# A change to a kernel

A Trainium2 kernel in raw Bass. Each change is traced through the code before it is run; then its result is given, and at the end why.

## The inputs

From the reference program:

~~~python
D_MODEL = 1024
BATCH = 1
SEQ = 2048
DEPTH = 1
DEC_BATCH = 8
DEC_SEQ = 16
PAST_LEN = 512
CHUNK = 64
D_MIX = D_MODEL
D_A = D_MIX // 2
G_A = 4
C_A = D_A // G_A
GMLP_BLOCK = 128
D_B = D_MIX - D_A
H_B = 4
DK = D_B // H_B
DV = DK
CONV_W = 4
D_QKV = 3 * D_B
DN_CHUNK = 64
D_FF = -(-8 * D_MODEL // (3 * 256)) * 256
D_IN = 2 * D_A + 4 * D_B + 2 * H_B
EPS = 1e-6
kernel_name = "hymba_gmlp_gated_deltanet_stream_step"
_drawn_inputs = setup_inputs
def setup_inputs(seed: int = 0) -> dict:
    key = jax.random.key(seed)
    ks = jax.random.split(key, 24)
    def nrm(k, shape, s):
        return jax.random.normal(k, shape, jnp.float32) * s
    dt = jnp.exp(jax.random.uniform(ks[7], (DEPTH, H_B), jnp.float32, math.log(1e-3), math.log(1e-1)))
    return {
        "x_prompt": nrm(ks[0], (BATCH, SEQ, D_MODEL), 1.0),
        "x_sample": nrm(ks[1], (DEC_BATCH, DEC_SEQ, D_MODEL), 1.0),
        "state_gdn": nrm(ks[2], (DEPTH, DEC_BATCH, H_B, DK, DV), 0.3),
        "state_conv": nrm(ks[3], (DEPTH, DEC_BATCH, CONV_W - 1, D_QKV), 1.0),
        "w_in": nrm(ks[4], (DEPTH, D_MODEL, D_IN), D_MODEL ** -0.5),
        "conv_w": nrm(ks[5], (DEPTH, CONV_W, D_QKV), CONV_W ** -0.5),
        "a_log": jnp.log(jax.random.uniform(ks[6], (DEPTH, H_B), jnp.float32, 1.0, 16.0)),
        "dt_bias": dt + jnp.log(-jnp.expm1(-dt)),
        "gdn_norm": 1.0 + nrm(ks[8], (DEPTH, DV), 0.05),
        "gmlp_ws": nrm(ks[9], (DEPTH, G_A, GMLP_BLOCK, GMLP_BLOCK), GMLP_BLOCK ** -0.5),
        "gmlp_bs": 1.0 + nrm(ks[10], (DEPTH, G_A, GMLP_BLOCK), 0.05),
        "gmlp_norm": 1.0 + nrm(ks[11], (DEPTH, D_A), 0.05),
        "w_o": nrm(ks[12], (DEPTH, D_MIX, D_MODEL), D_MIX ** -0.5),
        "norm1": 1.0 + nrm(ks[13], (DEPTH, D_MODEL), 0.05),
        "norm2": 1.0 + nrm(ks[14], (DEPTH, D_MODEL), 0.05),
        "w_gate": nrm(ks[15], (DEPTH, D_MODEL, D_FF), D_MODEL ** -0.5),
        "w_up": nrm(ks[16], (DEPTH, D_MODEL, D_FF), D_MODEL ** -0.5),
        "w_down": nrm(ks[17], (DEPTH, D_FF, D_MODEL), D_FF ** -0.5),
        "final_norm": 1.0 + nrm(ks[18], (D_MODEL,), 0.05),
    }
def setup_inputs(seed=0):
    import zlib
    import numpy as np
    out = dict(_drawn_inputs(seed))
    spreads = {}
    factors = {'gdn_norm': 3.014, 'gmlp_bs': 3.867}
    for name, (base, spread) in spreads.items():
        noise = np.random.default_rng([zlib.crc32(name.encode()), seed]).standard_normal(out[name].shape)
        drawn = base * np.exp(spread * noise) if base else spread * noise
        out[name] = __import__('jax').numpy.asarray(drawn.astype(out[name].dtype))
    for name, factor in factors.items():
        out[name] = (out[name] * factor).astype(out[name].dtype)
    return out
~~~

## The kernel

This version passes the check below. Parts that the changes do not touch are left out, as marked.

~~~python
import math
from contextlib import ExitStack
import concourse.bass as bass
from concourse import mybir
P = 128
D_MODEL = 1024
SEQ = 2048
DEC_BATCH, DEC_SEQ = 8, 16
CHUNK = 64
D_A = 512
G_A = 4
C_A = D_A // G_A
H_B = 4
# ... lines 14 to 17 left out
LEVELS = 7
LV_P = 6
# ... lines 20 to 24 left out
B_S, C_S, LV_S = DEC_BATCH, DEC_SEQ, 3
# ... lines 26 to 33 left out
def mix_setup(nc, ctx):
    def sb(name, shape, dt=F32):
        return ctx.enter_context(nc.sbuf_tensor(name, shape, dt))
    return dict(
        ident=sb("ident", [P, P]),
        ones=sb("ones", [P, P]),
        upto=sb("upto", [P, P]),
        after=sb("after", [P, P]),
        link=sb("link", [P, LEVELS, P]),
# ... lines 43 to 57 left out
MACRO = 4
# ... lines 59 to 63 left out
def prompt_buffers(region):
    KC = D_MODEL // P
    flat = region[:].rearrange("p c n -> p (c n)")
# ... lines 67 to 118 left out
def prompt_phase(nc, sh, region, a, a_s):
    TILES = a["x"].shape[0]
    KC = D_MODEL // P
    W = H_B * P
    NT = MACRO * P
    MACROS = TILES // MACRO
    LV = LV_P
    SMALL = 4
    NI = len(ORDER)
    SLOT = NI
    ITEMS = MACROS * NI
    DONE = TILES - MACRO
# ... lines 131 to 137 stand in the diff
    column["ba", 0] = w_dram.shape[2] - P
    def kind(n):
# ... lines 140 to 148 left out
        last = max(i for i in range(NI) if ORDER[i][0] in names and kind(i) == what)
        return 16 * sum(1 for i in range(j * NI + last + 1) if kind(i) == what and nth(i) % 2 == ring)
    with nc.cleanup_on_exit(), ExitStack() as ctx:
        def sb(name, shape, dt=F32):
# ... lines 153 to 158 stand in the diff
        hraw, wraw, cin, conv, plain, ba, xf, h = (
            bufs[x] for x in ("hraw", "wraw", "cin", "conv", "plain", "ba", "xf", "h"))
        rc, yT, lt, LXs, kq_eb, v_rows, k_dec = (bufs[x] for x in ("rc", "yT", "lt", "LX", "kq_eb", "v_rows", "k_dec"))
# ... lines 162 to 185 left out
        mt = sb("mt", [P, H_B, P])
        attn = sb("attn", [P, H_B, P])
# ... lines 188 to 193 stand in the diff
        sq_a = sb("sq_a", [P, G_A, P])
        sq_a_hi = sb("sq_a_hi", [P, G_A, P], F32R)
        sq_a_lo = sb("sq_a_lo", [P, G_A, P], F32R)
        sq_q = sb("sq_q", [P, H_B, P])
        sq_o = X
# ... lines 199 to 204 left out
        ws_in = X
        region_flat = region[:].rearrange("p c n -> p (c n)")
        w_s, at = [], 0
# ... lines 208 to 212 left out
        r_k, r_q = (rc_flat[:, H_B * B_S * P + i * W:H_B * B_S * P + (i + 1) * W].rearrange("p (h i) -> p h i", h=H_B)
# ... lines 214 to 241 left out
        gb = [bank(f"gb{i}") for i in range(5)]
        gs = bank("gs")
        heads = [x[:].rearrange("p (h i) -> p h i", h=H_B) for x in gb]
        ks_qs = [gb[i][:].rearrange("p (h a i) -> p h a i", a=2, i=P) for i in (2, 3)]
        ba_s = gb[2][:, 0:2 * H_B]
        o_views = [(slice(2 * i, 2 * i + 2), x[:, :, 1]) for i, x in enumerate(ks_qs)]
        tail_banks = [gb[0], gb[1], gs]
        gs_cols = gs[:].rearrange("p (t c) -> p t c", t=MACRO)
        gs_small = gs[:, 0:2 * MACRO * H_B].rearrange("p (a t h) -> p a t h", a=2, t=MACRO)
        names = """ahead_loaded set_loaded set_masks ws_turned ws_copied ws_ready masks_r
# ... lines 252 to 254 left out
            small_pe gates_ready g_upto_ready
            silu_ready z_ready u_ready va_turned va_ready
# ... lines 257 to 263 stand in the diff
            wo_loaded first_added second_added h2_ready""".split()
        s = {x: sem(x) for x in names}
# ... lines 266 to 293 left out
        def sample_left(eng):
# ... lines 295 to 297 left out
            eng.wait_ge(s["lx_zeroed"], 1)
# ... lines 299 to 302 left out
        def past(eng, semaphore, count):
            if count > 0:
                eng.wait_ge(semaphore, count)
        def levels(t, l):
            return t * LV + l + 1
        def halves(x, l, s_):
# ... lines 309 to 318 stand in the diff
            done = [0]
            def upto(t, stop):
                while done[0] < (t + MACRO) * SLOT + stop:
                    sample_step(done[0])
                    quarter(done[0] // 4, done[0] % 4)
                    done[0] += 1
# ... lines 325 to 329 left out
        def _(sp):
            def load_weights(n):
# ... lines 332 to 336 left out
                elif n < ITEMS:
# ... lines 338 to 340 left out
            def store_stream(n):
                j = n // NI
                x = STREAMS.index(ORDER[n % NI])
                dst = a["rec"][j * MACRO:(j + 1) * MACRO, :, x * P:(x + 1) * P].rearrange("t p i -> p t i")
                ring = nth(n) % 2
                if kind(n) == "conv":
                    sp.wait_ge(s["tapped"], CONV_W * (nth(n) + 1))
                    sp.dma_start(dst, conv[:, ring].rearrange("p (t i) -> p t i", t=MACRO)).then_inc(conv_stored[ring], 16)
                else:
                    sp.wait_ge(s["plain_ready"], nth(n) + 1)
                    sp.dma_start(dst, plain[:, ring].rearrange("p (t i) -> p t i", t=MACRO)).then_inc(plain_stored[ring], 16)
            def load_wo(half):
                sp.wait_ge(s["hT_lo_ready"], KC * (MACROS + half))
                sp.dma_start(hraw, wo_dram[:, :, half * HC:(half + 1) * HC]).then_inc(s["wo_loaded"], 16)
            def load_rows(n):
                m, ring = nth(n), nth(n) % 2
                if kind(n) == "first":
                    if m < 2:
                        sp.wait_ge(plain_stored[ring], stored_by(MACROS - 1, ("z",), "plain", ring))
# ... lines 360 to 362 left out
                else:
# ... lines 364 to 367 left out
                    else:
                        sp.wait_ge(conv_stored[ring], stored_by(MACROS - 1, ("k", "q", "v"), "conv", ring))
                        sp.wait_ge(conv_stored[1 - ring], stored_by(MACROS - 1, ("k", "q", "v"), "conv", 1 - ring))
# ... lines 371 to 503 left out
            for t in range(-MACRO, TILES):
                slot(t)
                if t == TILES - MACRO:
                    with nc.allow_non_contiguous_dma(reason="three rows of 1536 once"):
                        sp.wait_ge(s["halo_out"], 12 * MACROS)
                        for x, lo in (("k", D_B), ("q", 0), ("v", 2 * D_B)):
                            at = "kqv".index(x) * 4
                            for c in range(4):
                                dst = a["new_conv"][:, lo + c * P:lo + (c + 1) * P].rearrange("r p -> p r")
                                sp.dma_start(dst, halo[:, at + c]).then_inc(s["rows_stored"], 16)
                if t == TILES - 2:
                    sp.wait_ge(s["hT_lo_ready"], KC * len(FRESH))
                    for dst, src in a["ahead"]:
                        sp.dma_start(dst, src).then_inc(s["ahead_loaded"], 16)
# ... lines 518 to 529 left out
        def _(pool):
# ... lines 531 to 543 left out
            pool.engine_nop().then_inc(sample_pool, now("ident"))
# ... lines 545 to 557 left out
            for l in range(LEVELS):
                b = 1 << l
                v = sh["link"][:, l, :].rearrange("p (n s r) -> p n s r", s=2, r=b)[:, :, 1, :]
# ... lines 561 to 571 left out
            pool.memset(LXs[:, 0:LV_S], 0.0).then_inc(sample_pool, now("lx_zeroed"))
            pool.wait_ge(tails_stored, 16)
            for l in range(LV_S):
                pool.wait_ge(sample_dve, dve_of["mt"])
                if l >= 2:
                    pool.wait_ge(sample_pe, pe_of[f"lx{l - 2}"])
                pool.tensor_tensor(lt[:, l % 2], mt[:], over_heads(sh["link"][:, l + 1, :]), ALU.mult)\
# ... lines 579 to 585 stand in the diff
                act.preload_act_table_set("natural_log_exp_and_others")
            def split_weights(n):
                if n < ALL:
                    act.wait_ge(raw_loaded[n % 2], 16 * (n // 2 + 1))
                    past(act, s["item_done"], n - RING_W + 1)
                    act.activation(w_hi[:, n % RING_W], wraw[:, n % 2], ACT.Copy).then_inc(s["w_hi_ready"], 1)
            def split_h(j, part):
                if j < MACROS:
                    act.wait_ge(s["hraw_ready"], 2 * MACRO * (j + 1) - (1 if part < 2 else 0))
                else:
                    act.wait_ge(s["wo_loaded"], 16 * (j - MACROS + 1))
# ... lines 597 to 600 left out
                for k in (2 * part, 2 * part + 1):
                    act.activation(hT_hi[:, k], hraw[:, k], ACT.Copy).then_inc(s["hT_hi_ready"], 1)
            def keep_item(n):
                act.wait_ge(s["item_done"], n + 1)
                ring = nth(n) % 2
                if kind(n) == "conv":
                    past(act, s["tapped"], CONV_W * (nth(n) - 1))
                    past(act, s["halo_out"], nth(n) - 1)
                    act.activation(cin[:, ring, CONV_W - 1:CONV_W - 1 + NT], pr[n % 2][:], ACT.Copy).then_inc(s["kept"], 1)
                elif kind(n) == "ba":
                    past(act, s["ba_turned"], n // NI)
                    act.activation(ba, pr[n % 2][:], ACT.Copy).then_inc(s["ba_ready"], 1)
                else:
                    past(act, plain_stored[ring], 16 * (nth(n) // 2))
                    act.activation(plain[:, ring], pr[n % 2][:], ACT.Copy).then_inc(s["plain_ready"], 1)
# ... lines 616 to 628 left out
            def sample_front():
                act.wait_ge(sample_pool, pool_of["ident"])
                act.wait_ge(sample_x_loaded, 16)
                act.activation(h_s, xf_s, ACT.Square, accum_out=ssum[:]).then_inc(sample_act, now("squared"))
# ... lines 633 to 638 left out
            def sample_stream(j):
# ... lines 640 to 648 left out
                if j < 2:
                    act.wait_ge(sample_act, act_of[f"silu_{x}"])
                    act.activation(sq[j][:], act3[j][:], ACT.Square).then_inc(sample_act, now(f"sq_{x}"))
# ... lines 652 to 666 left out
            def sample_rsqrt(dst, src, product, ln, to, scale, bias=None):
                act.wait_ge(sample_pe, pe_of[product])
                act.activation(dst, src, ACT.Ln, bias=sh["eps"][:], scale=scale).then_inc(sample_act, now(ln))
                act.wait_ge(sample_act, act_of[ln])
                if bias is None:
                    act.activation(dst, dst, ACT.Exp, scale=-0.5).then_inc(sample_act, now(to))
                else:
                    act.activation(dst, dst, ACT.Exp, scale=-0.5, bias=bias).then_inc(sample_act, now(to))
            def sample_level(l):
                act.wait_ge(sample_pe, pe_of[f"lx{l}"])
                if l == 0:
                    act.wait_ge(sample_pool, pool_of["lx_zeroed"])
                act.activation(halves(LX[l], l, 0), half_bank(gb[0], l), ACT.Copy).then_inc(sample_act, now(f"lx{l}"))
            def sample_step(quarter_no):
# ... lines 681 to 688 left out
                if i == 5:
# ... lines 690 to 694 left out
                    act.activation(gates_s[:], gb[4][:, 0:gates_s.shape[1]], ACT.Exp).then_inc(sample_act, now("gates"))
# ... lines 696 to 700 left out
                if i == 16:
                    act.wait_ge(sample_dve, dve_of["ya"])
                    act.wait_ge(sample_dve, dve_of["kn"])
                    act.activation(sq_a[:], ya[:], ACT.Square).then_inc(sample_act, now("sq_a"))
# ... lines 705 to 711 left out
                if i == 31:
                    act.wait_ge(sample_pe, pe_of["rest_turned"])
                    act.activation(v_rows, heads[0], ACT.Copy).then_inc(sample_act, now("v_rows"))
# ... lines 715 to 719 left out
                if i == 37:
# ... lines 721 to 724 left out
                    last.then_inc(sample_act, now("sq_o"))
# ... lines 726 to 731 left out
            def front(m, rows, spare=None):
# ... lines 733 to 740 left out
                act.activation(junk_rows, rows[:], ACT.Square, accum_out=ssum[:]).then_inc(s["squared"], 1)
# ... lines 742 to 769 left out
            def rsqrt(src, count, ln_sem, ready, t, scale, bias):
                act.wait_ge(count, t + 1)
                act.activation(r[:], src, ACT.Ln, bias=bias, scale=scale).then_inc(ln_sem, 1)
# ... lines 773 to 781 left out
            def key_norms(t):
                act.wait_ge(s["k_turned"], t + 1)
                past(act, s["root_k_ready"], t)
                for h_ in range(H_B):
                    if h_ > 0:
                        act.wait_ge(s["ssk_ready"], t * H_B + h_)
                    act.activation(junk[:], heads[1][:, h_], ACT.Square, accum_out=k_norm[:, 0, h_:h_ + 1])\
# ... lines 789 to 795 left out
            def scaled_values(t):
                act.wait_ge(s["v_turned"], t + 1)
                act.wait_ge(s["root_k_ready"], t + 1)
                past(act, s["delta_pe"], t)
                for h_ in range(H_B):
                    last = act.activation(v_rows[:, h_], heads[0][:, h_], ACT.Copy, scale=k_norm[:, 3, h_:h_ + 1])
                last.then_inc(s["v_rows_ready"], 1)
            def query_squares(t):
                act.wait_ge(s["silu_ready"], t + 1)
                past(act, s["sso_pe"], t)
# ... lines 806 to 813 stand in the diff
                act.activation(sq_a[:], ya[:], ACT.Square).then_inc(s["sq_a_ready"], 1)
                act.activation(sq_a_hi[:], ya[:], ACT.Square).then_inc(s["sq_a_hi_ready"], 1)
            def scale_delta(t):
                act.wait_ge(s["delta_pe"], t + 1)
                past(act, s["s_pe"], t)
                for h_ in range(H_B):
                    last = act.activation(delta[:, h_], heads[1][:, h_], ACT.Copy, scale=beta_n[:, h_:h_ + 1])
# ... lines 821 to 829 stand in the diff
            def slot(t):
                j = (t + MACRO) // MACRO
# ... lines 832 to 837 left out
                if (t + MACRO) % MACRO == 1 and j < MACROS:
# ... lines 839 to 843 left out
                if t < 0 and (t + MACRO) % MACRO == 1 and j < MACROS:
# ... lines 845 to 912 left out
        def _(dve):
# ... lines 914 to 933 left out
            def conv_tap(n, i):
# ... lines 935 to 938 left out
                src = cin[:, ring, i:i + NT]
                if i == 0:
                    dve.wait_ge(s["halo_in"], m + 1)
                    past(dve, conv_stored[ring], 16 * (m // 2))
                    dve.tensor_scalar(conv[:, ring], src, w, None, ALU.mult).then_inc(s["tapped"], 1)
                else:
                    dve.wait_ge(s["tapped"], CONV_W * m + i)
                    dve.scalar_tensor_tensor(out=conv[:, ring], in0=src, scalar=w, in1=conv[:, ring], op0=ALU.mult,
                                             op1=ALU.add).then_inc(s["tapped"], 1)
# ... lines 948 to 968 left out
            def add_item(n):
                m, ring = nth(n), nth(n) % 2
                dve.wait_ge(s["item_done"], n + 1)
                if kind(n) == "first":
                    dve.wait_ge(half_loaded[ring], 16 * (m // 2 + 1))
                    dve.tensor_tensor(plain[:, ring], pr[n % 2][:], plain[:, ring], ALU.add).then_inc(s["first_added"], 1)
# ... lines 975 to 1019 left out
            def sample_tap(j, i):
# ... lines 1021 to 1027 left out
                for c in range(4):
                    o = conv_s[:, c].rearrange("p (b r) -> p b r", b=B_S)
                    src = cin_s[:, 4 * j + c, :, i:i + C_S]
# ... lines 1031 to 1036 left out
            def sample_gates():
                dve.wait_ge(sample_act, act_of["eb_raw"])
                dve.wait_ge(sample_pe, pe_of["ba"])
                dve.tensor_tensor(small_s[:, 1, :], ba_s[:, H_B:], sh["dt_bias"][:], ALU.add).then_inc(sample_dve, now("xa"))
# ... lines 1041 to 1043 left out
                dve.tensor_scalar(small_s[:, 5, :], small_s[:, 0, :], 1.0, None, ALU.add).then_inc(sample_dve, now("b1"))
# ... lines 1045 to 1047 left out
                dve.scalar_tensor_tensor(out=small_s[:, 6, :], in0=small_s[:, 1, :], scalar=0.0, in1=small_s[:, 4, :],
                                         op0=ALU.max, op1=ALU.add).then_inc(sample_dve, now("sp"))
# ... lines 1050 to 1064 left out
            def sample_keys():
                dve.wait_ge(sample_act, act_of["decay"])
                dve.tensor_tensor(decay[:], decay[:], over_heads(upto_s[:]), ALU.mult).then_inc(sample_dve, now("decay"))
# ... lines 1068 to 1075 left out
            def sample_products():
# ... lines 1077 to 1081 left out
                last.then_inc(sample_dve, now("mt"))
                dve.wait_ge(sample_dve, dve_of["mt"])
                dve.scalar_tensor_tensor(out=XT[:], in0=mt[:], scalar=-1.0, in1=over_heads(sh["link"][:, 0, :]),
                                         op0=ALU.mult, op1=ALU.mult).then_inc(sample_dve, now("xt_neg"))
                dve.wait_ge(sample_dve, dve_of["xt_neg"])
                dve.tensor_tensor(XT[:], XT[:], over_heads(sh["ident"][:]), ALU.add).then_inc(sample_dve, now("xt"))
                dve.wait_ge(sample_dve, dve_of["xt"])
                dve.transpose(flat(X[:]), flat(XT[:])).then_inc(sample_dve, now("x"))
# ... lines 1090 to 1096 left out
            def sample_level(l):
                dve.wait_ge(sample_pe, pe_of[f"xlx{l}"])
                dve.wait_ge(sample_dve, dve_of[f"x{l - 1}" if l else "x"])
                even = halves(X[:], l, 0)
                dve.tensor_tensor(even, even, half_bank(gb[1], l), ALU.subtract).then_inc(sample_dve, now(f"x{l}"))
                dve.wait_ge(sample_dve, dve_of[f"x{l}"])
                dve.transpose(flat(XT[:]), flat(X[:])).then_inc(sample_dve, now(f"xT{l}"))
# ... lines 1104 to 1122 left out
            def sample_step(quarter_no):
# ... lines 1124 to 1130 left out
                if i == 14:
                    dve.wait_ge(sample_pe, pe_of["sa"])
                    dve.tensor_tensor(ya[:], heads[3], bs_s[:], ALU.add).then_inc(sample_dve, now("ya_bias"))
# ... lines 1134 to 1175 left out
                    sample_state(2)
                if i == 52:
# ... lines 1178 to 1183 stand in the diff
                if m == TILES:
                    dve.wait_ge(s["h_turned"], 2 * m)
# ... lines 1186 to 1193 left out
                dve.tensor_scalar(to, rows[:], rstd[:, 0:1], None, ALU.mult).then_inc(s["h_ready"], 1)
            def h_columns(i, m):
# ... lines 1196 to 1198 left out
                dve.tensor_tensor(hraw[:, 4 * i:4 * i + 4, (m % MACRO) * P:(m % MACRO + 1) * P], turned_rows,
                                  sh["cols"][:, 4 * i:4 * i + 4].rearrange("p (c a) -> p c a", a=1)
                                  .to_broadcast([P, 4, P]), ALU.mult).then_inc(s["hraw_ready"], 1)
            def per_tile(x):
                return x.rearrange("p (a h) -> p a h", a=1).to_broadcast([P, MACRO, H_B])
            def gates_raw(j):
# ... lines 1205 to 1210 left out
                dve.tensor_scalar(small[:, 5], small[:, 0], 1.0, None, ALU.add).then_inc(s["b1_ready"], 1)
                dve.wait_ge(s["b1_ready"], j + 1)
                dve.reciprocal(beta[:, j % 2], small[:, 5]).then_inc(s["beta_ready"], 1)
            def gates_sums(j):
                dve.wait_ge(s["lnx_ready"], j + 1)
                dve.scalar_tensor_tensor(out=small[:, 6], in0=small[:, 1], scalar=0.0, in1=small[:, 4],
                                         op0=ALU.max, op1=ALU.add).then_inc(s["sp_ready"], 1)
                dve.wait_ge(s["sp_ready"], j + 1)
                past(dve, s["small_pe"], j)
                dve.tensor_tensor(g[:], small[:, 6], per_tile(sh["neg_a"][:]), ALU.mult).then_inc(s["g_ready"], 1)
                dve.wait_ge(s["g_ready"], j + 1)
                dve.tensor_copy(g_parts[:, j % 2, 0], g[:]).then_inc(s["g_split"], 1)
                dve.wait_ge(s["g_split"], j + 1)
                dve.tensor_tensor(g_parts[:, j % 2, 1], g[:], g_parts[:, j % 2, 0].bitcast(F32), ALU.subtract)\
                   .then_inc(s["g_rest"], 1)
            def gates_spread(t):
                dve.wait_ge(s["g_rest"], t // MACRO + 1)
                past(dve, s["eb_pe"], t)
                for i in range(2):
                    wide = g_parts[:, (t // MACRO) % 2, i, t % MACRO].bitcast(F32).rearrange("p (h a) -> p h a", a=1)\
                        .to_broadcast([P, H_B, P])
                    last = dve.tensor_tensor(g_upto[:, i], over_heads(sh["upto"][:]), wide, ALU.mult)
                last.then_inc(s["g_upto_ready"], 1)
            def mask_decay(t):
                dve.wait_ge(s["decay_exp"], t + 1)
                dve.tensor_tensor(decay[:], decay[:], over_heads(sh["upto"][:]), ALU.mult).then_inc(s["decay_ready"], 1)
            def decayed(t):
# ... lines 1238 to 1240 left out
                dve.tensor_tensor(kq_eb[:].rearrange("p a h i -> p a (h i)"),
                                  rc[:, t % 2, 0:8].rearrange("p (a h) i -> p a (h i)", a=2),
                                  eb[:].rearrange("p (a h) i -> p a (h i)", a=1).to_broadcast([P, 2, W]), ALU.mult)\
                   .then_inc(s["kq_eb_ready"], 1)
            def products(t):
                dve.wait_ge(s["inv_k_ready"], t + 1)
                past(dve, s["delta_ready"], t)
                dve.tensor_tensor(beta_n[:], beta[:, (t // MACRO) % 2, t % MACRO], k_norm[:, 2], ALU.mult)\
                   .then_inc(s["beta_n_ready"], 1)
# ... lines 1250 to 1272 stand in the diff
                dve.tensor_tensor(attn[:], heads[3], decay[:], ALU.mult).then_inc(s["attn_ready"], 1)
            def decayed_keys(t):
# ... lines 1275 to 1279 left out
                                             gates[:, (t // MACRO) % 2, 0, t % MACRO, h_:h_ + 1], None, ALU.mult)
                last.then_inc(s["k_dec_ready"], 1)
# ... lines 1282 to 1302 stand in the diff
                dve.tensor_tensor(ya[:], heads[3], bs[:], ALU.add).then_inc(s["ya_bias"], 1)
                dve.wait_ge(s["ya_bias"], t + 1)
                dve.wait_ge(s["u_ready"], t + 1)
                dve.tensor_tensor(ya[:], ya[:], rc[:, t % 2, 16:20], ALU.mult).then_inc(s["ya_mul"], 1)
            def split_gmlp_squares(t):
                dve.wait_ge(s["sq_a_ready"], t + 1)
                dve.wait_ge(s["sq_a_hi_ready"], t + 1)
                dve.tensor_tensor(sq_a_lo[:], sq_a[:], sq_a_hi[:].bitcast(F32), ALU.subtract).then_inc(s["sq_a_lo_ready"], 1)
            def rest(t):
                dve.wait_ge(s["ks_pe"], t + 1)
                dve.wait_ge(s["v_rows_ready"], t + 1)
                dve.tensor_tensor(v_rows[:], v_rows[:], heads[4], ALU.subtract).then_inc(s["rest_ready"], 1)
# ... lines 1315 to 1321 left out
            def state(t):
                dve.wait_ge(s["s_pe"], t + 1)
                dve.wait_ge(s["gates_ready"], t // MACRO + 1)
                for h_ in range(H_B):
                    last = dve.scalar_tensor_tensor(out=S[:, h_], in0=S[:, h_],
                                                    scalar=gates[:, (t // MACRO) % 2, 1, t % MACRO, h_:h_ + 1],
                                                    in1=heads[3][:, h_], op0=ALU.mult, op1=ALU.add)
                last.then_inc(s["s_ready"], 1)
# ... lines 1330 to 1336 stand in the diff
                                         op0=ALU.mult, op1=ALU.mult).then_inc(s["o_norm_ready"], 1)
# ... lines 1338 to 1340 left out
            def slot(t):
                j = (t + MACRO) // MACRO
                if t >= 0:
                    upto(t, 3)
                    decayed(t)
                    upto(t, 5)
                    products(t)
# ... lines 1348 to 1354 stand in the diff
                for l in range(LV):
# ... lines 1356 to 1367 stand in the diff
                        if l == 1:
                            split_gmlp_squares(t)
                        if l == 4:
# ... lines 1371 to 1378 stand in the diff
                if t >= 0:
# ... lines 1380 to 1383 left out
                upto(t, SLOT)
# ... lines 1385 to 1413 left out
        def _(pe):
# ... lines 1415 to 1446 left out
            def sample_rows():
                pe.wait_ge(sample_pool, pool_of["ident"])
                pe.wait_ge(sample_set_loaded, 16 * 8)
                pe.transpose(gb[1][:, 0:COLS], rows_in[0:COLS], sh["ident"][0:COLS, 0:COLS]).then_inc(sample_pe, now("rows"))
# ... lines 1451 to 1501 left out
            def sample_level_lx(l):
                pe.wait_ge(sample_pool, pool_of[f"lt{l}"])
# ... lines 1504 to 1523 left out
            def sample_step(quarter_no):
# ... lines 1525 to 1560 left out
                if i == 18:
                    pe.wait_ge(sample_act, act_of["sq_a"])
                    pe.matmul(gb[4][:], sh["ones"][:], flat(sq_a[:]), start=True, stop=True).then_inc(sample_pe, now("ssa"))
# ... lines 1564 to 1597 left out
                if i == 39:
                    pe.wait_ge(sample_act, act_of["sq_o"])
                    pe.matmul(gb[4][:], sh["ones"][:], flat(sq_o[:]), start=True, stop=True).then_inc(sample_pe, now("sso"))
# ... lines 1601 to 1618 left out
            def turn_h(i, m):
                if i == 0:
# ... lines 1621 to 1626 left out
                    elif m > MACRO:
                        pe.wait_ge(s["gates_ready"], min((m - 1) // MACRO, MACROS))
# ... lines 1629 to 1656 left out
            def turn_va(t):
# ... lines 1658 to 1660 left out
                pe.wait_ge(s["gates_ready"], min((t + 6) // MACRO, MACROS))
# ... lines 1662 to 1669 left out
            def decays(t):
                pe.wait_ge(s["g_upto_ready"], t + 1)
                past(pe, s["lx_ready"], t * LV)
                over_partitions(gb[0][:], "after_r", g_upto[:, 0], g_upto[:, 1]).then_inc(s["decay_pe"], 1)
                past(pe, s["delta_ready"], t)
                over_partitions(gb[1][:], "ones_r", g_upto[:, 0], g_upto[:, 1]).then_inc(s["eb_pe"], 1)
# ... lines 1676 to 1686 left out
            def turn_values(t):
                pe.wait_ge(s["decay_exp"], t + 1)
                for h_ in range(H_B):
                    last = pe.transpose(heads[0][:, h_], rc[:, t % 2, 8 + h_], sh["ident"][:])
# ... lines 1691 to 1700 left out
                    last = pe.matmul(heads[3][:, c], va[:, c], wsT[:, c], start=True, stop=True)
                last.then_inc(s["sa_pe"], 1)
# ... lines 1703 to 1745 stand in the diff
                for h_ in range(H_B):
                    last = pe.matmul(heads[4][:, h_], k_eb[:, h_], S[:, h_], start=True, stop=True)
                last.then_inc(s["ks_pe"], 1)
            def gmlp_norm(t):
                pe.wait_ge(s["sq_a_lo_ready"], t + 1)
                pe.wait_ge(s["rest_ready"], t + 1)
                over_partitions(gb[4][:], "ones_r", sq_a_hi[:], sq_a_lo[:]).then_inc(s["ssa_pe"], 1)
            def solve(t):
                pe.wait_ge(s["rest_ready"], t + 1)
                pe.wait_ge(s["xT_new"], levels(t, LV - 1))
                for h_ in range(H_B):
                    last = pe.matmul(heads[1][:, h_], XT[:, h_], v_rows[:, h_], start=True, stop=True)
                last.then_inc(s["delta_pe"], 1)
# ... lines 1759 to 1768 left out
                last.then_inc(s["s_pe"], 1)
# ... lines 1770 to 1776 stand in the diff
                    upto(t, 4)
                    turn_keys(t)
# ... lines 1779 to 1782 left out
                if (t + MACRO) % MACRO == 1 and j < MACROS:
                    upto(t, 6)
                    turn_gates(j)
                for l in range(LV):
                    upto(t, 9 + 2 * l)
                    if l == 4 and (t + MACRO) % MACRO == 1 and j < MACROS:
# ... lines 1789 to 1809 left out
                    state(t)
# ... lines 1811 to 1820 stand in the diff
            sample_columns("q")
            sample_masks()
# ... lines 1823 to 1844 left out
def out_buffers(region):
    KC = D_MODEL // P
    flat = region[:].rearrange("p c n -> p (c n)")
    taken, views = 0, {}
    rc_at = KC * MACRO * P + 2 * KC * P + 4 * D_MODEL + 2 * (4 + MACRO * P) + 2 * MACRO * P
    for name, shape, axes, at in (
            ("wraw", (PER, 2, KC, P), "p (a b c d) -> p a b c d", 0),
            ("acc", (GROUP, D_MODEL), "p (a b) -> p a b", None),
            ("fnorm", (D_MODEL,), None, None),
            ("ident", (P,), None, None),
            ("gate_act", (2, GROUP * P // 2), "p (a b) -> p a b", None),
# ... lines 1856 to 1881 left out
def out_phase(nc, bufs, x_tiles, mixed, done, w_o, norm2_row, w_gate, w_up, w_down, final_norm, y_tiles):
    TILES = len(x_tiles)
# ... lines 1884 to 1893 left out
    with nc.cleanup_on_exit(), ExitStack() as ctx:
# ... lines 1895 to 1899 left out
        wraw, wdraw, gate_act, act, fnorm, ident = (bufs[x] for x in ("wraw", "wdraw", "gate_act", "act", "fnorm", "ident"))
# ... lines 1901 to 2245 left out
            def past(semaphore, count):
                if not (isinstance(count, int) and count == 0):
                    pe.wait_ge(semaphore, count)
# ... lines 2249 to 2342 left out
def stream_step(nc, t, outs, scratch, streams, rows1, h2_tiles):
# ... lines 2344 to 2353 left out
    with nc.sbuf_tensor("w_in_sb", [P, D_MODEL // P, weights["w_in"].shape[1]], F32) as region:
# ... lines 2355 to 2389 left out
~~~

## The check

Each version is built for the chip and then run in the instruction-level simulator with its race detector on. The run must end, and the outputs must be finite and agree with the reference within bounds. A version can fail by a data race, a semaphore race, a deadlock, NaN or inf, wrong values, a read of memory that it has not written, or a refusal by the build. The simulator fills memory that was never written with NaN and refuses most reads of bytes that still belong to an earlier tile. The race detector takes semaphore waits and drains, with what follows from them, as order. Queue order serves between TensorE's matmuls and transposes, except in the row-tile case below; on another engine it does not order a compute instruction's write after an earlier compute instruction's read, whatever the distance. It also counts as data races, when nothing orders them, two engines on one PSUM bank and 32-partition quadrant, reads included; two matmuls from different row tiles of one tiling mode into one bank and quadrant; and two Pool instructions in which different Q7 cores both read or both write the same 16 partitions, the cores being counted from each operand's start partition. A wait on an engine's compute instruction covers its earlier compute instructions. Most reads of SBUF or PSUM bytes last written under another tensor's name are refused, padding included.

## Change 1, to the kernel above

~~~diff
--- before.py
+++ after.py
@@ -131,7 +131,7 @@
     ALL = ITEMS + 2 * DONE
     FRESH = [j * NI for j in range(MACROS + 1)] + [ITEMS + DONE]
     HC = D_MODEL // 2
-    HP = P // 2
+    HP, QP = P // 2, P // 4
     wo_dram = a["w_o"].rearrange("(c p) n -> p c n", p=P)
     w_dram = a["w_in"].rearrange("(c p) n -> p c n", p=P)
     column = stream_columns()
@@ -153,6 +153,8 @@
             return ctx.enter_context(nc.sbuf_tensor(name + "_p", shape, dt))
         def sem(name):
             return nc.alloc_semaphore(name=name + "_p")
+        def flat(x):
+            return x.rearrange("p h i -> p (h i)")
         with nc.sbuf_tensor("early", [P, early_columns()], F32) as early:
             first = early_buffers(early)
         bufs = prompt_buffers(region)
@@ -188,6 +190,15 @@
         X = sb("X", [P, H_B, P])
         XT = sb("XT", [P, H_B, P])
         LX = [LXs[:, l] for l in range(LV)]
+        spare = [flat(LXs[:, l])[:, W // 4:] for l in range(SMALL)]
+        m32, X32, XT32 = (x[:, 0:W // 4].rearrange("p (h i) -> p h i", h=H_B) for x in spare[0:3])
+        link32 = spare[3][:, 0:(SMALL + 1) * QP].rearrange("p (l i) -> p l i", i=QP)
+        ident32 = spare[3][:, (SMALL + 1) * QP:(SMALL + 2) * QP]
+        lt32 = flat(lt[:, 0]).rearrange("p (l h i) -> p l h i", l=SMALL, h=H_B)
+        LX16 = [flat(LXs[:, l])[:, 0:W // 8].rearrange("p (h i) -> p h i", h=H_B) for l in range(SMALL)]
+        LX32 = flat(LXs[:, SMALL])[:, 0:W // 4].rearrange("p (h i) -> p h i", h=H_B)
+        LX64 = flat(LXs[:, SMALL + 1])[:, 0:W // 2].rearrange("p (h i) -> p h i", h=H_B)
+        sq_p = lt[:, 1]
         S = sb("S", [P, H_B, P])
         delta = sb("delta", [P, H_B, P])
         ya = sb("ya", [P, G_A, P])
@@ -257,7 +268,7 @@
             decay_pe eb_pe decay_exp eb_ready decay_ready kq_eb_ready
             k_turned ssk_ready ln_k inv_k_ready root_k_ready beta_n_ready
             kk_pe qk_pe v_turned v_rows_ready sq_q_ready k_dec_ready mt_ready attn_ready
-            xt_neg xt_ready x_ready lt_ready lx_pe lx_ready xlx_pe xlxT_pe x_new xT_new lx_zeroed
+            m32_ready masks32 xt_neg xt_ready x_ready lt_ready lx_pe lx_ready xlx_pe xlxT_pe x_new xT_new lx_zeroed
             sa_pe ya_bias ya_mul sq_a_ready sq_a_hi_ready sq_a_lo_ready ssa_pe ln_a ra_ready ya_ready
             ks_pe rest_ready delta_pe delta_ready o_pe s_pe s_ready sq_o_ready sq_sum_ready sso_pe ln_o ro_ready
             o_norm_ready y_ready y_stored s_stored rows_stored mask_step
@@ -309,10 +320,16 @@
             return x.rearrange("p h (n s r) -> p (h n) s r", s=2, r=2 << l)[:, :, s_, :]
         def half_bank(bank_, l):
             return bank_[:, 0:W // 2].rearrange("p (n r) -> p n r", r=2 << l)
+        def rows32():
+            return [slice(n * QP, (n + 1) * QP) for n in range(4)]
+        def even16(x, l):
+            return x.rearrange("p h (m s r) -> p h m s r", s=2, r=2 << l)[:, :, :, 0, :]
+        def low(bank_, width):
+            return bank_[:, 0:H_B * width].rearrange("p (h i) -> p h i", h=H_B)
+        def quadrants():
+            return [(n, slice(n * HP, n * HP + QP), slice(n * HP + QP, (n + 1) * HP)) for n in range(2)]
         def over_heads(mask):
             return mask.rearrange("p (a i) -> p a i", a=1).to_broadcast([P, H_B, P])
-        def flat(x):
-            return x.rearrange("p h i -> p (h i)")
         def early_streams(t):
             return t < TILES and t % MACRO > 0
         def paced(quarter, sample_step):
@@ -579,7 +596,8 @@
                     .then_inc(sample_pool, now(f"lt{l}"))
             pool.wait_ge(sample_pe, pe_of["s3"])
             pool.memset(S[:], 0.0)
-            pool.memset(LXs[:, LV_S:], 0.0).then_inc(s["lx_zeroed"], 1)
+            pool.memset(X[:], 0.0)
+            pool.memset(XT[:], 0.0).then_inc(s["lx_zeroed"], 1)
         @block.scalar
         def _(act):
             def exp_and_ln():
@@ -806,8 +824,13 @@
                 act.activation(sq_q[:], rc[:, t % 2, 4:8], ACT.Square, scale=math.sqrt(EPS * DK * DV)).then_inc(s["sq_q_ready"], 1)
             def level(l, t):
                 act.wait_ge(s["lx_pe"], levels(t, l))
-                rows = slice(HP, P) if l == LV - 1 else slice(0, P)
-                act.activation(halves(LX[l], l, 0)[rows], half_bank(gb[0], l)[rows], ACT.Copy).then_inc(s["lx_ready"], 1)
+                if l < SMALL:
+                    dst, src = LX16[l], low(gb[0], QP // 2)
+                elif l == SMALL:
+                    dst, src = LX32, low(gb[0], QP)
+                else:
+                    dst, src = LX64[HP:], low(gb[0], HP)[HP:]
+                act.activation(dst, src, ACT.Copy).then_inc(s["lx_ready"], 1)
             def gmlp_squares(t):
                 act.wait_ge(s["ya_mul"], t + 1)
                 past(act, s["ssa_pe"], t)
@@ -821,9 +844,9 @@
                 last.then_inc(s["delta_ready"], 1)
             def output_squares(t):
                 act.wait_ge(s["o_pe"], t + 1)
-                act.wait_ge(s["x_new"], (t + 1) * (LV - 1))
+                past(act, s["sso_pe"], t)
                 act.wait_ge(s["lx_pe"], levels(t, LV - 1))
-                act.activation(sq_o[:], heads[2], ACT.Square).then_inc(s["sq_o_ready"], 1)
+                act.activation(sq_p, heads[2], ACT.Square).then_inc(s["sq_o_ready"], 1)
             def output_norm(t):
                 act.wait_ge(s["ya_ready"], t + 1)
                 rsqrt(heads[4], s["sso_pe"], s["ln_o"], s["ro_ready"], t, 1.0 / DV, eps_o[:])
@@ -1178,6 +1201,10 @@
                     sample_state(3)
                 if i == 75:
                     sample_left(dve)
+                    for rows in rows32():
+                        dve.tensor_copy(link32[rows], sh["link"][rows, 0:SMALL + 1, rows])
+                        last = dve.tensor_copy(ident32[rows], sh["ident"][rows, rows])
+                    last.then_inc(s["masks32"], 1)
             upto = paced(quarter, sample_step)
             def scale_rows(m, rows):
                 dve.wait_ge(s["rstd_ready"], m + 1)
@@ -1250,23 +1277,29 @@
                 dve.wait_ge(s["kk_pe"], t + 1)
                 dve.wait_ge(s["decay_ready"], t + 1)
                 dve.wait_ge(s["beta_n_ready"], t + 1)
+                past(dve, s["lx_pe"], t * LV)
                 for h_ in range(H_B):
                     last = dve.scalar_tensor_tensor(out=mt[:, h_], in0=heads[2][:, h_], scalar=beta_n[:, h_:h_ + 1],
                                                     in1=decay[:, h_], op0=ALU.mult, op1=ALU.mult)
                 last.then_inc(s["mt_ready"], 1)
                 dve.wait_ge(s["mt_ready"], t + 1)
-                dve.scalar_tensor_tensor(out=XT[:], in0=mt[:], scalar=-1.0, in1=over_heads(sh["link"][:, 0, :]),
+                past(dve, s["xlx_pe"], t * (LV - 1))
+                for rows in rows32():
+                    last = dve.tensor_copy(m32[rows], mt[rows, :, rows])
+                last.then_inc(s["m32_ready"], 1)
+                dve.wait_ge(s["m32_ready"], t + 1)
+                dve.wait_ge(s["masks32"], 1)
+                dve.scalar_tensor_tensor(out=XT32, in0=m32, scalar=-1.0, in1=per_head(link32[:, 0]),
                                          op0=ALU.mult, op1=ALU.mult).then_inc(s["xt_neg"], 1)
                 dve.wait_ge(s["xt_neg"], t + 1)
-                dve.tensor_tensor(XT[:], XT[:], over_heads(sh["ident"][:]), ALU.add).then_inc(s["xt_ready"], 1)
+                dve.tensor_tensor(XT32, XT32, per_head(ident32), ALU.add).then_inc(s["xt_ready"], 1)
                 dve.wait_ge(s["xt_ready"], t + 1)
-                past(dve, s["sso_pe"], t)
-                dve.transpose(flat(X[:]), flat(XT[:])).then_inc(s["x_ready"], 1)
-                masked_rows(0, t)
-            def masked_rows(l, t):
-                past(dve, s["lx_pe"], levels(t, l - 2))
-                dve.tensor_tensor(lt[:, l % 2], mt[:], over_heads(sh["link"][:, l + 1, :]), ALU.mult)\
-                   .then_inc(s["lt_ready"], 1)
+                dve.transpose(flat(X32), flat(XT32)).then_inc(s["x_ready"], 1)
+                for l in range(SMALL):
+                    last = dve.tensor_tensor(lt32[:, l], m32, per_head(link32[:, l + 1]), ALU.mult)
+                last.then_inc(s["lt_ready"], 1)
+            def per_head(mask):
+                return mask.rearrange("p (a i) -> p a i", a=1).to_broadcast([P, H_B, QP])
             def attention(t):
                 dve.wait_ge(s["qk_pe"], t + 1)
                 past(dve, s["o_pe"], t)
@@ -1282,21 +1315,36 @@
             def level(l, t):
                 if l < LV - 1:
                     dve.wait_ge(s["xlx_pe"], t * (LV - 1) + l + 1)
+                if l < SMALL:
                     if l == 0:
                         dve.wait_ge(s["x_ready"], t + 1)
                     else:
                         dve.wait_ge(s["x_new"], t * (LV - 1) + l)
-                    even = halves(X[:], l, 0)
-                    dve.tensor_tensor(even, even, half_bank(gb[1], l), ALU.subtract).then_inc(s["x_new"], 1)
-                if l < SMALL:
+                    even = even16(X32, l)
+                    sub = gb[1][:, 0:W // 8].rearrange("p (h m r) -> p h m r", h=H_B, r=2 << l)
+                    dve.tensor_tensor(even, even, sub, ALU.subtract).then_inc(s["x_new"], 1)
                     dve.wait_ge(s["x_new"], t * (LV - 1) + l + 1)
-                    dve.transpose(flat(XT[:]), flat(X[:])).then_inc(s["xT_new"], 1)
-                    return
-                dve.wait_ge(s["xlxT_pe"], t * (LV - SMALL) + l - SMALL + 1)
-                dve.wait_ge(s["xT_new"], levels(t, l - 1))
-                rows = slice(0, HP) if l == LV - 1 else slice(0, P)
-                odd = halves(XT[:], l, 1)[rows]
-                dve.tensor_tensor(odd, odd, half_bank(gb[2], l)[rows], ALU.subtract).then_inc(s["xT_new"], 1)
+                    dve.transpose(flat(XT32), flat(X32)).then_inc(s["xT_new"], 1)
+                elif l == SMALL:
+                    dve.tensor_scalar(X[QP:HP, :, 0:QP], low(gb[1], QP)[QP:HP], -1.0, None, ALU.mult)\
+                       .then_inc(s["x_new"], 1)
+                    dve.wait_ge(s["xlxT_pe"], 2 * t + 1)
+                    for n, even, odd in quadrants():
+                        last = dve.tensor_scalar(XT[even, :, odd], low(gb[2], QP)[even], -1.0, None, ALU.mult)
+                    last.then_inc(s["xT_new"], 1)
+                else:
+                    dve.wait_ge(s["xlxT_pe"], 2 * t + 2)
+                    dve.tensor_scalar(XT[0:HP, :, HP:], low(gb[2], HP)[0:HP], -1.0, None, ALU.mult)\
+                       .then_inc(s["xT_new"], 1)
+            def diagonals(t):
+                past(dve, s["delta_pe"], t)
+                past(dve, s["lx_pe"], t * LV)
+                dve.wait_ge(s["x_new"], t * (LV - 1) + SMALL)
+                dve.wait_ge(s["xT_new"], levels(t, SMALL - 1))
+                for n, rows in enumerate(rows32()):
+                    dve.tensor_copy(XT[rows, :, rows], XT32[rows])
+                    if n < 2:
+                        dve.tensor_copy(X[rows, :, rows], X32[rows])
             def gmlp(t):
                 dve.wait_ge(s["sa_pe"], t + 1)
                 past(dve, s["y_ready"], t)
@@ -1330,7 +1378,7 @@
             def sum_squares(t):
                 dve.wait_ge(s["sq_o_ready"], t + 1)
                 dve.wait_ge(s["sq_q_ready"], t + 1)
-                dve.tensor_tensor(sq_o[:], sq_o[:], sq_q[:], ALU.add).then_inc(s["sq_sum_ready"], 1)
+                dve.tensor_tensor(sq_p, sq_p, sq_q[:], ALU.add).then_inc(s["sq_sum_ready"], 1)
             def output(t):
                 dve.wait_ge(s["ro_ready"], t + 1)
                 dve.scalar_tensor_tensor(out=o_norm[:], in0=heads[2], scalar=sh["cols"][:, 12:13], in1=r[:],
@@ -1348,7 +1396,6 @@
                     upto(t, 7)
                     attention(t)
                     decayed_keys(t)
-                    masked_rows(1, t)
                 if (t + MACRO) % MACRO == 1 and j < MACROS:
                     upto(t, 8)
                     gates_raw(j)
@@ -1356,12 +1403,14 @@
                     upto(t, 10 + 2 * l)
                     if t >= 0:
                         level(l, t)
+                    if l == 2 and (t + MACRO) % MACRO == 1 and j < MACROS:
+                        gates_sums(j)
                     upto(t, 11 + 2 * l)
                     if l == 0 and fronted(t) is not None:
                         scale_rows(fronted(t), xf)
                     if t >= 0:
-                        if l < SMALL and l + 2 < LV:
-                            masked_rows(l + 2, t)
+                        if l == SMALL - 1:
+                            diagonals(t)
                         if l == 0:
                             gmlp(t)
                             rest(t)
@@ -1371,8 +1420,6 @@
                             gmlp_out(t)
                     if l in (1, 3) and fronted(t) is not None:
                         h_columns(l // 2, fronted(t))
-                    if l == 2 and (t + MACRO) % MACRO == 1 and j < MACROS:
-                        gates_sums(j)
                     if l == 4 and 0 <= t + 1 < TILES:
                         gates_spread(t + 1)
                 upto(t, 24)
@@ -1703,43 +1750,50 @@
             def of_head(bank_, h_):
                 return bank_[:, h_ * P // 2:(h_ + 1) * P // 2]
             def level_lx(l, t):
-                pe.wait_ge(s["lt_ready"], levels(t, l))
                 if l > 0:
                     pe.wait_ge(s["x_new"], t * (LV - 1) + l)
                 else:
+                    pe.wait_ge(s["lt_ready"], t + 1)
                     pe.wait_ge(s["x_ready"], t + 1)
                     pe.wait_ge(s["v_rows_ready"], t + 1)
                 for h_ in range(H_B):
-                    if l == LV - 1:
-                        last = pe.matmul(of_head(gb[0], h_)[HP:], lt[0:HP, l % 2, h_, HP:], X[0:HP, h_, 0:HP],
-                                         start=True, stop=True)
+                    if l < SMALL:
+                        for rows in rows32():
+                            last = pe.matmul(low(gb[0], QP // 2)[rows, h_], lt32[rows, l, h_],
+                                             even16(X32[:, h_:h_ + 1], l)[rows, 0], start=True, stop=True)
+                    elif l == SMALL:
+                        for n, even, odd in quadrants():
+                            last = pe.matmul(low(gb[0], QP)[odd, h_], mt[even, h_, odd], X32[even, h_],
+                                             start=True, stop=True)
                     else:
-                        last = pe.matmul(of_head(gb[0], h_), lt[:, l % 2, h_], halves(X[:, h_:h_ + 1], l, 0),
+                        last = pe.matmul(low(gb[0], HP)[HP:, h_], mt[0:HP, h_, HP:], X[0:HP, h_, 0:HP],
                                          start=True, stop=True)
                 last.then_inc(s["lx_pe"], 1)
             def level_xlx(l, t):
                 pe.wait_ge(s["lx_ready"], levels(t, l))
                 if l == 0:
                     pe.wait_ge(s["xt_ready"], t + 1)
+                    pe.wait_ge(s["k_dec_ready"], t + 1)
                 else:
                     pe.wait_ge(s["xT_new"], levels(t, l - 1))
-                if l < LV - 1:
-                    if l == 0:
-                        pe.wait_ge(s["k_dec_ready"], t + 1)
+                if l < SMALL:
                     for h_ in range(H_B):
-                        last = pe.matmul(of_head(gb[1], h_), XT[:, h_], halves(LX[l][:, h_:h_ + 1], l, 0),
-                                         start=True, stop=True)
+                        for rows in rows32():
+                            last = pe.matmul(low(gb[1], QP // 2)[rows, h_], XT32[rows, h_], LX16[l][rows, h_],
+                                             start=True, stop=True)
                     last.then_inc(s["xlx_pe"], 1)
-                if l < SMALL:
-                    return
-                for h_ in range(H_B):
-                    if l == LV - 1:
-                        last = pe.matmul(of_head(gb[2], h_)[0:HP], LX[l][HP:, h_, 0:HP], XT[HP:, h_, HP:],
-                                         start=True, stop=True)
-                    else:
-                        last = pe.matmul(of_head(gb[2], h_), LX[l][:, h_], halves(XT[:, h_:h_ + 1], l, 1),
-                                         start=True, stop=True)
-                last.then_inc(s["xlxT_pe"], 1)
+                elif l == SMALL:
+                    for h_ in range(H_B):
+                        last = pe.matmul(low(gb[1], QP)[QP:HP, h_], XT32[QP:HP, h_], LX32[QP:HP, h_], start=True, stop=True)
+                    last.then_inc(s["xlx_pe"], 1)
+                    for h_ in range(H_B):
+                        for n, even, odd in quadrants():
+                            last = pe.matmul(low(gb[2], QP)[even, h_], LX32[odd, h_], XT32[odd, h_], start=True, stop=True)
+                    last.then_inc(s["xlxT_pe"], 1)
+                else:
+                    for h_ in range(H_B):
+                        last = pe.matmul(low(gb[2], HP)[0:HP, h_], LX64[HP:, h_], XT[HP:, h_, HP:], start=True, stop=True)
+                    last.then_inc(s["xlxT_pe"], 1)
             def keys_state(t):
                 pe.wait_ge(s["kq_eb_ready"], t + 1)
                 past(pe, s["ln_o"], t)
@@ -1770,7 +1824,7 @@
             def output_norm(t):
                 pe.wait_ge(s["ln_a"], t + 1)
                 pe.wait_ge(s["sq_sum_ready"], t + 1)
-                pe.matmul(gb[4][:], sh["ones"][:], flat(sq_o[:]), start=True, stop=True).then_inc(s["sso_pe"], 1)
+                pe.matmul(gb[4][:], sh["ones"][:], flat(sq_p), start=True, stop=True).then_inc(s["sso_pe"], 1)
             def slot(t):
                 j = (t + MACRO) // MACRO
                 if t >= 0:
@@ -1811,10 +1865,9 @@
                 if 0 <= t + 1 < TILES:
                     upto(t, 22)
                     decays(t + 1)
+                upto(t, SLOT)
                 if t >= 0:
-                    upto(t, 24)
                     output_norm(t)
-                upto(t, SLOT)
                 if 0 <= t + 1 < TILES and not early_streams(t + 1):
                     turn_va(t + 1)
             sample_rows()
~~~

### Trace

1. Hunks in order.
- Constants: `QP = 32`. `flat` moves up.
- Views: `spare`, `m32`, `X32`, `XT32`, `link32`, `ident32` and `LX16`/`LX32`/`LX64` over `LXs`; `lt32` over `lt[:, 0]`; `sq_p = lt[:, 1]`.
- Semaphores: `m32_ready`, `masks32` are new.
- Helpers: `rows32`, `even16`, `low`, `quadrants`.
- Pool: zeroes `X` and `XT` in place of `LXs[:, LV_S:]`.
- ACT: `level` copies 16, 32 or 64 columns per head from `gb[0]`; `output_squares` writes `sq_p`.
- DVE: compact masks at i == 75; `products`, `level`, `diagonals` and `sum_squares` change; `masked_rows` goes; `gates_sums` moves earlier.
- PE: 32-row matmuls in `gb[0]`, `gb[1]`, `gb[2]`; `output_norm` reads `sq_p` and moves after `upto(t, SLOT)`.

2. Bounds. W = 512. `spare[l]` is columns 128:512 of level l; `m32`, `X32`, `XT32` take its first 128, that is 4 heads by 32. `link32` takes 5·32 = 160 columns and `ident32` 160:192, inside 384. `LX16` takes 0:64, so it never meets `spare`. `LX32` takes 0:128 of level 4 and `LX64` 0:256 of level 5. `lt32` is 4·4·32 = 512 columns exactly, so `sq_p` is apart from it. SBUF does not grow.

3. Are the new bytes written before a read? `LXs[:, 3:]` is no longer zeroed. `link32` and `ident32` are filled in all four row blocks before `masks32`, and `products` waits `masks32`. `m32` is written in four row blocks and `m32_ready` awaited. `XT32`, then `X32`, follow under `xt_neg` and `xt_ready`. `LX16` and `LX32` are written on all 128 partitions, `LX64` on 64:128, where PE reads it. Closed.

4. Does the zeroing of `X` and `XT` race with the sample phase? Pool waits `pe_of["s3"]`. PE's sample readers of XT and X that feed the delta come before the state products. `sq_o` (still X) is read by PE at i == 39. DVE consumes the last state at i == 52. The exact PE step of `s3` is left out, but placement near that step puts it after 39. DVE passes `sample_left`, which waits `lx_zeroed`, at i == 75, and slots -4..-1 precede tile 0. So DVE's writes to X and XT follow the memsets.

5. Block algebra. For l = 0..3, r = 2, 4, 8, 16 and m = 8, 4, 2, 1, so 16 even columns per head. `lt32` holds `m32` under link l+1 and everything stays inside 32x32 diagonal blocks. `transpose` of [128, 128] works on 32x32 blocks, which gives each head's transpose. At l = 4, `mt[even, h, odd]` times `X32[even]` lands on the odd rows. `X[32:64, :, 0:32]` becomes minus the product, and `XT[even, :, odd]` minus its transpose for both pairs. At l = 5, X[0:64, 0:64] needs its upper-right block zero; the memset gives that and nothing writes it. XT[96:, :, 64:96] and XT[64:, :, 0:64] are likewise zero and unwritten. Dropping the masks for l = 4, 5 is exact, because those blocks lie wholly off the diagonal. Values agree.

6. Counts per tile: `lx_pe` 6, `lx_ready` 6, `xlx_pe` 5, `x_new` 5 (levels 0..4), `xT_new` 4+1+1 = 6, `xlxT_pe` 2, `lt_ready` 1. At t = 0, PE level 5 waits `x_new` 5 and then `xT_new` 5, and solve waits `levels(0, 5)` = 6. At t = 7, `xlxT_pe` waits are 15 and 16. At t = 15, lx level 5 waits `x_new` 80 and DVE's last wait is `xlxT_pe` 32. All are met.

7. Row tiles sharing a quadrant. For l < 4, row tile n writes quadrant n. At l = 4, `gb[0]` quadrant 1 comes from row tile 0, after level 3 wrote it from row tile 1. Ordered? Lx level 4 waits `x_new` of level 3, behind `xlx_pe`, `lx_ready` and `lx_pe` of level 3. Yes. `gb[2]` takes quadrant 0 from tile 1 and quadrant 2 from tile 3. Level 5 then writes 0:64 from rows 64:128, after the `xT_new` of level 4. `gb[1]` quadrant 1 comes from tile 1 both times. The Trainium skill allows starts at 0/32/64/96, with the column tile given by the output's start.

8. Bank overlap of engines. ACT reads `gb[0]` before `lx_ready`, and PE's next write there is behind it, directly or through `x_new`. `decays(t+1)` waits `lx_ready` t·6+6. DVE reads `gb[1]` before `x_new`/`xT_new`; solve waits the last `xT_new`. DVE's read of kk in `gb[2]` precedes `mt_ready`, so also `x_ready`. ACT's read of v in `gb[0]` is covered by `v_rows_ready`. No collision.

9. Does ACT at l = 4 read unwritten PSUM? It copies 128 columns on all partitions, while PE wrote quadrants 1 and 3. Quadrants 0 and 2 hold level 3 results in columns 0:64 and the value transposes in 64:128. These are finite, written and ordered, and the copied rows are never used. Closed.

10. Writes after reads on DVE's own queue. The level l transpose reads `X32`; level l+1 writes it after `xlx_pe` l+1, which PE issues after `xT_new` l. `diagonals` reads `X32`/`XT32` with no increment of its own. The next `products` waits `lx_pe` t·6, whose level 5 matmul waited the level 4 `x_new`, issued after `diagonals`. That wait also covers PE's `xlxT` reads of `XT32`, issued after the last `xlx_pe`. `m32` is read last before `lt_ready`, which precedes PE's levels and hence `xlx_pe`. The PE reads of `mt` are under the same `lx_pe` wait. `diagonals` writes XT after `delta_pe` t and X after `lx_pe` t·6. Its reads wait `x_new` and `xT_new` of level 3.

11. `LX16`, `LX32`, `LX64` are reused each tile. ACT writes after this tile's `lx_pe`, later on PE's queue than the previous tile's xlx reads. `sq_p`: ACT waits `sso_pe` t before overwriting, and that matmul waited `sq_sum_ready`. Removing the `x_new` wait there is sound, as X is no longer the target.

12. Moved pieces: deadlock? PE's `output_norm` now follows one more quarter, number 24. That quarter should take its operands from earlier quarters of ACT and DVE; the bodies are left out. Quarter 99 of a macro tile is the end of its item 24, so no fresh h is needed. `gates_sums` comes one quarter earlier on DVE and waits `lnx_ready`, fed by `gates_raw` at quarter 8. ACT's place for it is left out. No printed line makes a cycle.

13. Operands. The matmul output [32, 16] against a moving [32, m, r] differs only in dims, with equal counts. DVE copies keep the same partitions for input and output. The subtraction has three free dims and one PSUM input. X and XT memsets on Pool both start at partition 0. All legal.

14. Forecast. No printed line gives a fault. The riskiest access is `diagonals`' unsignalled read of `X32`/`XT32` against the next `products`, closed by `past(dve, s["lx_pe"], t * LV)`. What remains is the hidden quarter bodies around the two moves and the hidden place of `s3`. A pass is expected.

Verdict before the run: it passes the check (chance of passing: 82 in 100).

### Result

The version passed the check. It also gave the right result on a Trainium2 chip.

## Why change 1 passed

A near version failed with a data race:

~~~text
RaceCondition: Serialization hazard (Pool instruction with Q7 core 2 writing SBUF partitions 32-47 then Pool instruction with Q7 core 0 writing SBUF partitions 32-47): the earlier instruction is Pool instruction #61 and engine Pool is only synchronized with Pool instructions through #58 when the current instruction issues; two Q7 cores both reading, or both writing, the same 16 SBUF partitions at the same time can corrupt data and hang the Pool engine (seen on trn2 hardware). Make the Pool engine wait for the earlier instruction's completion before it issues the current one.
Earlier instruction:
I-1137 :  PL Memset out=[dt.float32@XT_p_set:[[512, 128], [1, 512]]] mode=Const constant=0 
[cut]
~~~

From that version to this one:

~~~diff
--- before.py
+++ after.py
@@ -269,5 +269,5 @@
             k_turned ssk_ready ln_k inv_k_ready root_k_ready beta_n_ready
             kk_pe qk_pe v_turned v_rows_ready sq_q_ready k_dec_ready mt_ready attn_ready
-            m32_ready xt_neg xt_ready x_ready lt_ready lx_pe lx_ready xlx_pe xlxT_pe x_new xT_new lx_zeroed
+            m32_ready masks32 xt_neg xt_ready x_ready lt_ready lx_pe lx_ready xlx_pe xlxT_pe x_new xT_new lx_zeroed
             sa_pe ya_bias ya_mul sq_a_ready sq_a_hi_ready sq_a_lo_ready ssa_pe ln_a ra_ready ya_ready
             ks_pe rest_ready delta_pe delta_ready o_pe s_pe s_ready sq_o_ready sq_sum_ready sso_pe ln_o ro_ready
@@ -598,9 +598,5 @@
             pool.memset(S[:], 0.0)
             pool.memset(X[:], 0.0)
-            pool.memset(XT[:], 0.0)
-            for rows in rows32():
-                pool.tensor_copy(link32[rows], sh["link"][rows, 0:SMALL + 1, rows])
-                last = pool.tensor_copy(ident32[rows], sh["ident"][rows, rows])
-            last.then_inc(s["lx_zeroed"], 1)
+            pool.memset(XT[:], 0.0).then_inc(s["lx_zeroed"], 1)
         @block.scalar
         def _(act):
@@ -1206,4 +1202,8 @@
                 if i == 75:
                     sample_left(dve)
+                    for rows in rows32():
+                        dve.tensor_copy(link32[rows], sh["link"][rows, 0:SMALL + 1, rows])
+                        last = dve.tensor_copy(ident32[rows], sh["ident"][rows, rows])
+                    last.then_inc(s["masks32"], 1)
             upto = paced(quarter, sample_step)
             def scale_rows(m, rows):
@@ -1289,4 +1289,5 @@
                 last.then_inc(s["m32_ready"], 1)
                 dve.wait_ge(s["m32_ready"], t + 1)
+                dve.wait_ge(s["masks32"], 1)
                 dve.scalar_tensor_tensor(out=XT32, in0=m32, scalar=-1.0, in1=per_head(link32[:, 0]),
                                          op0=ALU.mult, op1=ALU.mult).then_inc(s["xt_neg"], 1)
~~~

The place where this could most easily have broken is the filling of `link32` and `ident32`, which needs eight 32-row copies, one into each of the two at start partitions 0, 32, 64 and 96. In the near version Pool made them with `pool.tensor_copy(link32[rows], ...)` directly after `pool.memset(XT[:], 0.0)`. The stated check gives the rule: Q7 cores are counted from the operand's start partition. The memset starts at partition 0, so core 2 writes partitions 32-47. An operand starting at 32 gives those partitions to core 0. The message names core 2's `XT_p_set` Memset and then a Pool instruction in which core 0 writes 32-47, with nothing awaited between them. The second instruction is cut off; likely it is the copy with `rows` = 32:64.

This version moves the copies to Vector at `if i == 75:`, signals `last.then_inc(s["masks32"], 1)` and waits `dve.wait_ge(s["masks32"], 1)` before `link32` is first read. Pool keeps `pool.memset(S[:], 0.0)`, `pool.memset(X[:], 0.0)` and `pool.memset(XT[:], 0.0)`, all from partition 0, so the core map is the same in each. The GPSIMD page says that consecutive Pool instructions are no barrier between cores, which supports the hazard; the start-partition count comes from the stated check, and the message fits it.

The trace in hindsight. The forecast was right. Step 13 decided the point that the near version broke, noting that the X and XT memsets "both start at partition 0"; it left out the S memset just before, which also covers all partitions from 0. Step 3 closed the masks through `masks32`. Step 14 named `diagonals` as the riskiest access and did not name the Pool core map as the risk. Step 7 says "`gb[1]` quadrant 1 comes from tile 1 both times"; that holds for levels 3 and 4, as printed. Steps 4 and 12 rested on left-out lines: the place of `s3`, the quarter bodies and ACT's part of the gates. The pass settles those doubts for the simulator, and the chip run gave the right result.

To carry over. When setup work on 32-row blocks is given to Pool beside full-height Pool instructions, count the Q7 cores from each operand's start partition and look for a completion wait between differing starts.
